# A change to a kernel

A Trainium2 kernel in raw Bass for eight cores. Each change is traced through the code before it is run; then its result is given, and at the end why.

## The inputs

From the reference program:

~~~python
D_MODEL = 1024
BATCH = 16
SEQ = 2048
DEPTH = 4
D_FF = 2816
FFN_RES_WEIGHT = 0.5
CONV_A_CH = 512
CONV_A_WIDTH = 31
CONV_B_CH = 512
CONV_B_WIDTH = 3
NSA_HEADS = 16
NSA_KV_GROUPS = 1
NSA_HEADS_PER_GROUP = NSA_HEADS // NSA_KV_GROUPS
HEAD_DIM = 64
CMP_BLOCK = 32
CMP_STRIDE = 16
CMP_HIDDEN = 128
SLC_BLOCK = 64
SLC_TOPK = 16
WINDOW = 512
Q_BLOCK = 128
POOL_WINDOWS = (2, 4, 8, 16)
POOL_GROUP_CH = 64
POOL_CH = len(POOL_WINDOWS) * POOL_GROUP_CH
REL_BUCKETS = 32
REL_MAX_DIST = 128
DN_ALPHA = (2 * DEPTH) ** 0.25
DN_BETA = (8 * DEPTH) ** -0.25
N_EVEN = (DEPTH + 1) // 2
N_ODD = DEPTH // 2
EVEN_IN = 2 * CONV_A_CH + 3 * CONV_B_CH
EVEN_OUT = CONV_A_CH + CONV_B_CH
NSA_Q = NSA_HEADS * HEAD_DIM
KV_W = NSA_KV_GROUPS * HEAD_DIM
NSA_GATES = 3 * NSA_HEADS
ODD_IN = NSA_Q + 6 * KV_W + NSA_GATES + POOL_CH
ODD_OUT = NSA_Q + POOL_CH
NEG_INF = -1e30
FORCE = 1e30
kernel_name = 'hybrid_conv_nsa_pool_macaron'
def setup_inputs(seed: int = 0) -> dict:
    key = jax.random.key(seed)
    keys = iter(jax.random.split(key, 40))
    def nrm(shape, scale):
        return jax.random.normal(next(keys), shape, jnp.float32) * scale
    D = D_MODEL
    return {
        'x': nrm((BATCH, SEQ, D), 1.0),
        'c': nrm((BATCH, D), 1.0),
        'ada_w': nrm((DEPTH, D, 9 * D), 0.2 * D ** -0.5),
        'ada_b': nrm((DEPTH, 9 * D), 0.02),
        'ln_g': 1.0 + nrm((DEPTH, 3, D), 0.02),
        'ln_b': nrm((DEPTH, 3, D), 0.02),
        'ffn_w_gate': nrm((DEPTH, 2, D, D_FF), D ** -0.5),
        'ffn_w_up': nrm((DEPTH, 2, D, D_FF), D ** -0.5),
        'ffn_w_down': nrm((DEPTH, 2, D_FF, D), DN_BETA * D_FF ** -0.5),
        'ev_w_in': nrm((N_EVEN, D, EVEN_IN), D ** -0.5),
        'ev_conv_a_w': nrm((N_EVEN, CONV_A_WIDTH, CONV_A_CH), CONV_A_WIDTH ** -0.5),
        'ev_conv_a_b': nrm((N_EVEN, CONV_A_CH), 0.02),
        'ev_norm_a_g': 1.0 + nrm((N_EVEN, CONV_A_CH), 0.02),
        'ev_norm_a_b': nrm((N_EVEN, CONV_A_CH), 0.02),
        'ev_conv_b_w': nrm((N_EVEN, CONV_B_WIDTH, CONV_B_CH), CONV_B_WIDTH ** -0.5),
        'ev_w_out': nrm((N_EVEN, EVEN_OUT, D), DN_BETA * EVEN_OUT ** -0.5),
        'od_w_in': nrm((N_ODD, D, ODD_IN), D ** -0.5),
        'od_cmp_pe_k': nrm((N_ODD, CMP_BLOCK, HEAD_DIM), 0.1),
        'od_cmp_pe_v': nrm((N_ODD, CMP_BLOCK, HEAD_DIM), 0.1),
        'od_cmp_w1_k': nrm((N_ODD, CMP_BLOCK * HEAD_DIM, CMP_HIDDEN), (CMP_BLOCK * HEAD_DIM) ** -0.5),
        'od_cmp_w2_k': nrm((N_ODD, CMP_HIDDEN, HEAD_DIM), CMP_HIDDEN ** -0.5),
        'od_cmp_w1_v': nrm((N_ODD, CMP_BLOCK * HEAD_DIM, CMP_HIDDEN), (CMP_BLOCK * HEAD_DIM) ** -0.5),
        'od_cmp_w2_v': nrm((N_ODD, CMP_HIDDEN, HEAD_DIM), CMP_HIDDEN ** -0.5),
        'od_pool_w': nrm((N_ODD, len(POOL_WINDOWS), POOL_GROUP_CH, POOL_GROUP_CH), POOL_GROUP_CH ** -0.5),
        'od_pool_scale': 1.0 + nrm((N_ODD, POOL_CH), 0.1),
        'od_w_out': nrm((N_ODD, ODD_OUT, D), DN_BETA * ODD_OUT ** -0.5),
        'rel_bias': nrm((REL_BUCKETS, NSA_HEADS), 0.5),
    }
~~~

## The kernel

This version passes the check below. Parts that the changes do not touch are left out, as marked.

~~~python
import heapq
import math
import numpy as np
import concourse.bass as bass
import concourse.mybir as mybir
from concourse.bass_utils import run_bass_kernel_spmd
F32 = mybir.dt.float32
BF16 = mybir.dt.bfloat16
AF = mybir.ActivationFunctionType
ALU = mybir.AluOpType
AX = mybir.AxisListType
D = 1024
S = 2048
NT = S // 128
DFF = 2816
NJ = DFF // 128
DEPTH = 4
NST = 3 * DEPTH
# ... lines 19 to 40 left out
        self.eng, self.fns, self.dur, self.prio, self.preds, self.nbytes = eng, fns, dur, prio, preds, nbytes
        self.cost = 1.0
class Prog:
# ... lines 44 to 52 left out
        self.ops = []
# ... lines 54 to 57 left out
        self.psum = nc.alloc_psum_tensor("psum", [128, 4096], F32)
    def _handle(self, space, name, shape, dt, off):
        key = (space, off, tuple(shape), str(dt))
# ... lines 61 to 70 left out
    def tile(self, name, shape, dt, off, space="sb"):
        n = int(np.prod(shape[1:])) * (2 if dt == BF16 else 4)
        h = self._handle(space, name, shape, dt, off)
        lo, hi = off, off + n
        deps, keep = set(), []
        for t in self.live[space]:
            segs, hit = [], False
            for a, b in t.segs:
                if a < hi and lo < b:
                    hit = True
                    if a < lo:
                        segs.append((a, lo))
                    if hi < b:
                        segs.append((hi, b))
                else:
                    segs.append((a, b))
            if hit:
                deps |= t.frontier()
                t.segs = segs
                t.dead = True
            if t.segs:
                keep.append(t)
        t = Tile(h, deps, [(lo, hi)])
        keep.append(t)
        self.live[space] = keep
        return t
# ... lines 97 to 101 left out
    def op(self, eng, dur, fns, r=(), w=(), prio=None, after=(), nbytes=0):
# ... lines 103 to 143 left out
    def dma(self, q, out, in_, nbytes, r=(), w=(), prio=None, after=(), transpose=False, cost=1.0, **kw):
        if transpose:
            f = lambda e: e.dma_start_transpose(out=out, in_=in_)
        else:
            f = lambda e: e.dma_start(out=out, in_=in_, **kw)
        i = self.op(q, 4.1e-6 * nbytes if transpose else 0.0, f, r, w, prio, after, nbytes)
        self.ops[i].cost = cost
        return i
# ... lines 152 to 161 left out
    def schedule(self):
        ops = self.ops
# ... lines 164 to 179 left out
        while True:
# ... lines 181 to 193 left out
            while f and f[0][0] <= best:
                _, i = heapq.heappop(f)
                heapq.heappush(rd, (ops[i].prio, i))
            _, i = heapq.heappop(rd)
# ... lines 198 to 220 left out
    def emit(self):
        nc, ops = self.nc, self.ops
        E = {"pe": nc.tensor, "act": nc.scalar, "dve": nc.vector, "pool": nc.gpsimd, "sp": nc.sync}
        sems, idx = [], {}
        for e in ("pe", "act", "dve", "pool"):
            idx[e] = len(sems)
            sems.append(nc.alloc_semaphore("s_" + e))
        base = {}
        for q, n in self.NSLOT.items():
            base[q] = len(sems)
            for j in range(n):
                sems.append(nc.alloc_semaphore("d_%s%d" % (q, j)))
# ... lines 233 to 235 left out
        last = [None] * n
# ... lines 237 to 239 left out
        for i in self.order:
            o = ops[i]
            e, eng = o.eng, E[o.eng]
# ... lines 243 to 261 left out
            for _, p in need:
                q = ops[p]
                if sn[q.slot] < q.cnt:
                    waits.append((q.slot, q.cnt))
                    np.maximum(sn, q.vc, out=sn)
            for s, c in waits[:0:-1]:
                eng.wait_ge(sems[s], c)
# ... lines 269 to 296 left out
class Ring:
    def __init__(self, P, name, shape, dt, off, n, space="sb"):
        self.P, self.name, self.shape, self.dt, self.n, self.space = P, name, shape, dt, n, space
        size = int(np.prod(shape[1:])) * (2 if dt == BF16 else 4)
        size = (size + 31) // 32 * 32
        self.offs = [off + i * size for i in range(n)] if not isinstance(off, (list, tuple)) else list(off)
        self.n = len(self.offs)
        self.i = 0
    def next(self):
        o = self.offs[self.i]
# ... lines 307 to 312 stand in the diff
            [(1, 0, 0), (1, 0, 1), (1, 2, 0), (1, 2, 1)]]
for _p in range(1, 6):
    for _k in (1, 0, 2):
        MODBANKS.append([(2 * _p + q // 2, _k, q % 2) for q in range(4)])
class Build:
    def __init__(self, stages=NST):
        self.nstages = stages
        nc = self.nc = bass.Bass("TRN2", target_bir_lowering=False)
        self.P = Prog(nc)
        self.inputs()
        self.common()
        self.gate = ()
        self.prologue()
        self.marks = []
        for s in range(stages):
            l, sub = divmod(s, 3)
# ... lines 329 to 338 left out
        return self.nc.dram_tensor(name, list(shape), F32, kind="ExternalInput").ap()
    def dint(self, name, shape, dt=F32):
        return self.P.dram(self.nc.dram_tensor(name, list(shape), dt, kind="Internal").ap())
    def mm(self, mms, r, w, dur=None, prio=None, after=(), part=0):
        if part and len(mms) > part:
            for i in range(0, len(mms), part):
                m = mms[i:i + part]
                self.mm(m, r, w, dur and dur * len(m) / len(mms), prio, after)
            return self.lastpe
        fns = []
        tot = 0.0
        for (o, l, rh, st, sp) in mms:
            fns.append(lambda e, o=o, l=l, rh=rh, st=st, sp=sp: e.matmul(o, l, rh, start=st, stop=sp, skip_group_check=True))
        if dur is None:
            n = 1
            for d in mms[0][2].shape[1:]:
                n *= d
            dur = len(mms) * max((n + 5) / 2400.0, 0.025)
        self.lastpe = self.P.op("pe", dur, fns, r, w, prio, after)
        return self.lastpe
# ... lines 359 to 365 left out
    def tt(self, out, in0, in1, op, r, w, n, eng="dve", rate=None, prio=None):
        rate = rate or (1.06e-3 if eng == "dve" else 2.2e-3)
        return self.P.op(eng, 0.15 + n * rate, lambda e: e.tensor_tensor(out=out, in0=in0, in1=in1, op=op), r, w, prio)
    def ts(self, out, in0, s1, s2, op0, op1, r, w, n, eng="dve", rate=1.06e-3, prio=None):
        if op1 is None:
            f = lambda e: e.tensor_scalar(out=out, in0=in0, scalar1=s1, scalar2=None, op0=op0)
        else:
            f = lambda e: e.tensor_scalar(out=out, in0=in0, scalar1=s1, scalar2=s2, op0=op0, op1=op1)
        return self.P.op(eng, 0.15 + n * rate, f, r, w, prio)
    def stt(self, out, in0, sc, in1, op0, op1, r, w, n, eng="dve", prio=None):
        return self.P.op(eng, 0.16 + n * 1.09e-3 + (1.1e-3 * n if eng == "pool" else 0), lambda e: e.scalar_tensor_tensor(out=out, in0=in0, scalar=sc, in1=in1, op0=op0, op1=op1), r, w, prio)
    def cp(self, out, in_, r, w, n, eng="dve", rate=1.1e-3, prio=None):
        if eng == "act":
            return self.P.op("act", 0.172 + n * 0.833e-3, lambda e: e.copy(out=out, in_=in_), r, w, prio)
        return self.P.op(eng, 0.15 + n * rate, lambda e: e.tensor_copy(out=out, in_=in_), r, w, prio)
    def ms(self, ap, val, w, eng="pool", n=64):
        return self.P.op(eng, 0.1 + n * 1e-3, lambda e: e.memset(ap, val), (), w)
    def bank(self, b, n=1):
        return self.P.tile("ps", (128, 512 * n), F32, b * 2048, "ps")
    def inputs(self):
        d = self.din
        self.x_d = d("x", (2, S, D))
# ... lines 388 to 392 left out
        self.wgu_d = d("wgu", (8, NJ, 128, 2048))
# ... lines 394 to 418 left out
        self.tabM_t = nc.dram_tensor("tabM", [16, 128, 384], BF16, kind="Internal")
        self.tabM = self.P.dram(self.tabM_t.ap())
        self.out = self.P.dram(nc.dram_tensor("out", [2, S, D], F32, kind="ExternalOutput").ap())
# ... lines 422 to 428 stand in the diff
        o = BASE + 161792
        self.xin = Ring(P, "xin", (128, D), F32, o, 3); o += 3 * 4096
        self.zr = Ring(P, "z", (128, D), F32, o, 3); o += 3 * 4096
        self.hbr = Ring(P, "hb", (128, D), BF16, o, 2); o += 2 * 2048
        self.vo = {}
        for n in ("G", "A1", "A0", "lg", "lb"):
            self.vo[n] = o
# ... lines 436 to 440 left out
        self.smtop = o
# ... lines 442 to 461 stand in the diff
        return c
    def mod_g(self, bank, psb):
        ps = psb()
        yield from self.mod_mms(bank, ps)
        c = self.mod_load(bank)
        self.tt(c[:, 0:512], ps[:, 0:512], c[:, 0:512], ALU.add, [ps, c], [c], 512)
# ... lines 468 to 493 stand in the diff
        P.dma("sp", x[0:33, 0:16], self.rbx_d[:, :], 2112, w=[(x, 0)])
        P.dma("sp", x[0:33, 16:400], self.ohp_d[:, :], 50688, w=[(x, 1)])
        for h8 in range(2):
            r = self.xin.next()
            rb = r[0:33, :].rearrange("p (h n) -> p h n", h=8)
            self.cp(rb, x[0:33, h8 * 8:h8 * 8 + 8].unsqueeze(2).to_broadcast([33, 8, 128]), [x], [r], 1024)
            for h in range(0, 8, 2):
                t = self.hbr.next()
                for i in range(2):
                    ps = psb()
                    self.mm([(ps[:, 0:384], rb[:, h + i, :], x[0:33, 16:400], True, True)], [r, x], [ps], dur=0.7)
                    self.cp(t[:, i * 384:(i + 1) * 384], ps[:, 0:384], [ps], [(t, i)], 384, "act")
                h0 = h8 * 8 + h
                P.dma("sp", self.tabM[h0:h0 + 2].rearrange("h p n -> p h n"), t[:, 0:768].rearrange("p (h n) -> p h n", h=2), 128 * 1536,
                      r=[t], w=[(self.tabM, h0)])
        yield
    def prologue(self):
        P = self.P
        cT = self.P.tile("cT", (128, 8, 2), F32, BASE + 59392)
        zpad = P.tile("zpad", (128, 4, 32), BF16, BASE + 59392 + 64)
        P.dma("sp", cT[:], self.cT_d.rearrange("(k p) b -> p k b", p=128), 8192, w=[cT])
        self.ms(self.condT[:], 0.0, [self.condT], "dve")
        self.act(self.condT[:, :, 0:2], cT[:], AF.Silu, [cT], [self.condT], 16)
        self.ms(zpad[:], 0.0, [zpad], "pool", 128)
# ... lines 518 to 545 stand in the diff
            t = self.P.tile("v" + n, (128, D), F32, self.vo[n])
            self.P.dma("sp", t[:], self.vecd[s, ty, b:b + 1, :].to_broadcast([128, D]), 128 * 4096,
                       r=[(self.vecd, (s, ty, 0)), (self.vecd, (s, ty, 1))], w=[t])
            v[n] = t
        return v
    def wo_load(self, s, b, wo, src, n):
        g = self.vecs(s, b, ("G",), (0,))["G"]
        for c in range(n):
# ... lines 554 to 567 stand in the diff
        P = self.P
        gt = b * NT + t
        rows = slice(t * 128, (t + 1) * 128)
        x = self.xin.next()
        src = self.x_d[b, rows, :] if s == 0 else self.xs[b, rows, :]
        P.dma("sp", x[:], src, 128 * 4096, r=[(self.xs, gt)], w=[x])
        z = self.zr.next()
        sm = self.sm.next()
        acc = (lambda k: dict(accum_out=sm[:, k:k + 1])) if norm == "act" else (lambda k: {})
        for h in range(2):
            hs = slice(h * 512, (h + 1) * 512)
# ... lines 579 to 590 left out
        if norm == "act":
# ... lines 592 to 596 left out
            self.tt(sm[:, 2:3], sm[:, 6:7], sm[:, 5:6], ALU.subtract, [(sm, 5), (sm, 6)], [(sm, 1)], 1)
# ... lines 598 to 601 left out
            P.op("dve", 0.2, lambda e: e.bn_aggr(out=sm[:, 0:2], in_=st[:].rearrange("p (a c) -> p a c", a=2)), [st], [(sm, 0)])
            P.op("dve", 0.15, lambda e: e.tensor_scalar_add(out=sm[:, 2:3], in0=sm[:, 1:2], scalar1=EPS), [(sm, 0)], [(sm, 1)])
# ... lines 604 to 614 stand in the diff
                self.stt(hb[:, h], z[:, h], rs, v["A0"][:, h], ALU.mult, ALU.add, [(z, i), (sm, 2), v["A0"]], [(hb, i)], D // parts)
            P.dma("sp", self.hs[(s + 1) % 2][b, rows, :], hb[:], 128 * 2048, r=[hb], w=[(self.hs[(s + 1) % 2], gt)])
        for i, h in enumerate(hf):
            self.stt(x[:, h], x[:, h], rs, v["lb"][:, h], ALU.mult, ALU.add, [(x, i), (sm, 2), v["lb"]], [(x, i)], D // parts)
        if last:
# ... lines 620 to 627 stand in the diff
        P = self.P
        fi = 2 * l + f
# ... lines 630 to 642 stand in the diff
        NA = 18
        wd = None
        for blk in range(4):
            b = blk // 2
            if blk % 2 == 0:
# ... lines 648 to 659 stand in the diff
                if k not in ats:
                    ats[k] = P.tile("act", (128, {0: 12, 12: NA - 12, NA: NJ - NA}[k], 1024), BF16, ACT_O + k * 2048)
                return ats[k], j - k
# ... lines 663 to 670 stand in the diff
                for u in range(2):
                    for q in range(2):
# ... lines 673 to 679 stand in the diff
                    sg = sgr.next()
                    self.act(sg[:], pss[0, q][:], AF.Silu, [pss[0, q]], [sg], 512)
                    self.tt(ta[:, ja, q * 512:(q + 1) * 512], sg[:], pss[1, q][:], ALU.mult, [sg, pss[1, q]], [(ta, (ja, q))], 512)
                if blk == 0 and j in (6, 9, 12, 15):
                    if wd is None:
                        wd = P.tile("wd", (128, NJ, D), BF16, WD_O)
                    c0 = (j - 6) * 2
                    c1 = min(NJ, c0 + 6)
                    P.dma("pool", wd[:, c0:c1, :], self.w_down[l, f, c0 * 128:c1 * 128, :].rearrange("(c p) d -> p c d", p=128),
# ... lines 689 to 702 stand in the diff
                if j >= 1:
                    while mods and next(mods[0], 1) == 1:
                        mods.pop(0)
            for mg in mods:
# ... lines 707 to 713 stand in the diff
                    for c0 in range(0, NJ, 6):
                        c1 = min(NJ, c0 + 6)
                        self.mm([(y[:], at(j)[0][:, at(j)[1], t * 128:(t + 1) * 128], wd[:, j, h * 512:(h + 1) * 512], j == 0, j == NJ - 1) for j in range(c0, c1)],
                                [(at(j)[0], (at(j)[1], t // 4)) for j in range(c0, c1)] + [(wd, c0)], [y])
                    return y
                self.ln_tail(s, b, t0 + t, yfn, v)
    def wcast(self, fi, j):
        if fi < 8 and j < NJ:
            wb = self.wb[fi % 2]
            self.P.dma("pool", wb[j], self.wgu_d[fi, j], 128 * 8192, w=[(wb, j)], after=self.gate)
    def even(self, s, jl):
        P = self.P
        P.boost = 0
        o = BASE
        hTr = Ring(P, "hTe", (128, 8, 512), BF16, o, 2); o += 16384
# ... lines 729 to 766 left out
        for gg in (1, 0, 3, 4, 2):
# ... lines 768 to 774 left out
        for g8 in range(8):
# ... lines 776 to 780 left out
            hT = hTr.next()
# ... lines 782 to 785 left out
            for c in range(4):
                th = Cc = M = CB = None
                for gg in (1, 0, 3, 4, 2):
                    ps = pr.next()
# ... lines 790 to 797 stand in the diff
                    elif gg == 0:
                        self.stt(U[:, c, :], th[:], 1.0, ps[:], ALU.add, ALU.mult, [th, ps], [(U, c)], 512)
                    elif gg == 3:
                        Cc = Ccr.next()
                        self.cp(Cc[:], ps[:], [ps], [Cc], 512, "act")
                    elif gg == 4:
# ... lines 804 to 818 left out
            for sh in range(4):
                c0 = g * 512 + 4 - sh
# ... lines 821 to 844 left out
            for x in range(2):
                pb = yb.next()
# ... lines 847 to 857 left out
            for t in range(4):
                tc = slice(t * 128, (t + 1) * 128)
                def yfn(h):
                    y = yb.next()
                    hs = slice(h * 512, (h + 1) * 512)
# ... lines 863 to 868 left out
    def odd(self, s, jl):
        P = self.P
        win = self.od_w_in[jl]
        o = BASE
# ... lines 873 to 879 stand in the diff
        bP = P.tile("biasP", (128, 4, 4, 128), BF16, o); o += 4096
        bD = P.tile("biasD", (128, 4, 4, 128), BF16, o); o += 4096
        assert o <= BASE + 59392
# ... lines 883 to 888 left out
        c1 = P.tile("c1", (128, 4), F32, o); o += 32
# ... lines 890 to 895 left out
        wg = P.tile("wg", (128, 8, 48), BF16, o); o += 768
# ... lines 897 to 920 left out
        for _ in range(2):
            ks2.append(P.tile("ksT", (128, S), BF16, o)); o += 4096
            kw2.append(P.tile("kwT", (128, S), BF16, o)); o += 4096
            vs2.append(P.tile("vsw", (128, NT, 2, 65), BF16, o)); o += 4160
# ... lines 925 to 927 left out
        for _ in range(2):
            kc2.append([P.tile("kcT", (128, 128), BF16, o + i * 256) for i in range(2)]); o += 512
            vc2.append(P.tile("vcx", (128, 97), BF16, o)); o += 224
# ... lines 931 to 936 left out
        misc1 = Ring(P, "po", (128, 512), F32, [2048 * i for i in (6, 7)], 2, "ps")
        misc4 = Ring(P, "po", (128, 512), F32, [2048 * i for i in (4, 5, 6, 7)], 4, "ps")
        Sr = Ring(P, "pS", (128, 1024), F32, [0, 4096], 2, "ps")
        pvr = Ring(P, "pv", (128, 512), F32, [8192, 10240], 2, "ps")
        col = lambda c0, n: win[:, c0:c0 + n].rearrange("(k p) n -> p k n", p=128)
        for (d0, c0, n) in ((0, 1024, 128), (128, 1152, 64), (192, 1280, 64)):
            P.dma("pool", wA[:, :, d0:d0 + n], col(c0, n), 1024 * n * 4, w=[(wA, d0)])
        for (d0, c0) in ((0, 1216), (64, 1344)):
            P.dma("pool", wV[:, :, d0:d0 + 64], col(c0, 64), 1024 * 256, w=[(wV, d0)])
        P.dma("pool", wu[:], col(1456, 256), 1 << 20, w=[wu])
        def loads1():
# ... lines 948 to 958 left out
            for b in range(2):
                self.ms(uh2[b][:, :, 0, :], 0.0, [(uh2[b], -1)], "dve", 32)
            self.ms(shb[64:96, :], 0.0, [shb], "dve", 64)
            P.dma("pool", shb[64:81, :], self.shiftbig_d[:, :], 16864, w=[shb])
            P.dma("pool", idb[:], self.ident_d[:, :], 65536, w=[idb])
            for b in range(2):
                for i in range(2):
                    self.ms(kc2[b][i][:], 0.0, [(kc2[b][i], 0), (kc2[b][i], 1)], "dve", 40)
# ... lines 967 to 978 stand in the diff
            for b in range(2):
                self.ms(vs2[b][:, :, :, 64:65], 1.0, [(vs2[b], -1)], "pool", 32)
                self.ms(ks2[b][64:96, :], 0.0, [(ks2[b], "x0")], "pool", 2048)
                self.ms(kw2[b][64:128, :], 0.0, [(kw2[b], "x0")], "pool", 2048)
                P.dma("pool", ks2[b][96:128, :], self.bi_d[:, :], 262144, w=[(ks2[b], "x1")])
            self.ms(wbd[:], 0.0, [wbd], "dve", 256)
            for gi in range(4):
                hh, cc = gi % 2, gi // 2
                P.dma("pool", wbd[hh * 64:(hh + 1) * 64, cc, hh * 64:(hh + 1) * 64], self.od_pool_w[jl, gi], 16384, r=[], w=[wbd])
            P.dma("sp", psc[:], self.od_pool_scale[jl], 1024, w=[psc])
            P.dma("sp", cor[:], self.corrw_d[:, :, :], 16384, w=[cor])
        def loads3():
# ... lines 991 to 994 left out
            P.dma("sp", bb[:], self.bbig_d[:, :], 32768, w=[bb], after=g)
            P.dma("sp", idf[:], self.ident_d[:, :], 65536, w=[idf], after=g)
        def w1_piece(i, ring):
            w = ring.next()
            P.dma("pool", w[:], self.od_w1[jl, :, i * 8:(i + 1) * 8, :], 128 * 4096, w=[w])
            return w
        state = {}
# ... lines 1002 to 1008 stand in the diff
            gs = slice(g * 512, (g + 1) * 512)
            for ch in range(2):
                ps = ring.next()
                self.mm([(ps[:], wA[:, k, ch * 128:(ch + 1) * 128], hT[:, k, :], k == 0, k == 7) for k in range(8)], [wA, hT], [ps], part=2)
                if ch == 0:
                    self.cp(kvc[:, gs], ps[:], [ps], [(kvc, g)], 512, prio=len(P.ops) - 600)
# ... lines 1015 to 1018 left out
            for t in range(4):
                self.mm([(ps[:, t * 128:(t + 1) * 128], hT[:, k, t * 128:(t + 1) * 128], wV[:, k, :], k == 0, k == 7) for k in range(8)],
                        [wV, hT], [(ps, t)], dur=8 * 0.06, part=4)
            self.cp(vs[:, g * 4:g * 4 + 4, :, 0:64], ps[:].rearrange("p (t a d) -> p t a d", t=4, a=2), [ps, (vs, -1)], [(vs, g)], 512, prio=len(P.ops) - 600)
            uh = uh2[b]
            ps = ring.next()
            for c in range(2):
                self.mm([(ps[:, c * 32:(c + 1) * 32], wu[:, k, c * 128:(c + 1) * 128], hT[:, k, :].rearrange("p (a t) -> p a t", a=2)[:, :, 240:256], k == 0, k == 7)
                         for k in range(8)], [wu, hT], [(ps, c)], dur=8 * 0.025)
            self.cp(uh[:, :, 2 * g + 1:2 * g + 3, :], ps[:, 0:64].rearrange("p (c a t) -> p c a t", c=2, a=2), [ps], [(uh, g)], 64, prio=len(P.ops) - 600)
# ... lines 1029 to 1036 stand in the diff
                pa, pb = p0[:, 0:128], p1[:, 0:128]
                pr_ = [p0, p1]
            pp = (pa, pb)
            wring = w1r if b else Ring(P, "w1", (128, 8, 128), BF16, list(w1r.offs) + [w1o, w1o + 2048], 4)
            for i in range(4):
                w = w1_piece(i, wring)
                for j in range(2):
                    ms = []
                    for l8 in range(4 * j, 4 * j + 4):
                        l = i * 8 + l8
                        for r in range(2):
                            R = slice(r * 64, (r + 1) * 64)
                            ms.append((pp[r][:, 0:127], w[R, l8, :], kvc[R, l:l + 2017:16], l == 0, l == 31))
                    if b == 0:
                        for l8 in range(4 * j, 4 * j + 4):
                            l = i * 8 + l8
                            for r in range(2):
                                R = slice(r * 64, (r + 1) * 64)
                                ms.append((pp[r][:, 127:128], w[R, l8, :], peT[R, l:l + 1], False, l == 31))
                    self.mm(ms, [w, kvc, peT], pr_, dur=4 * 0.06)
            for r in range(2):
                if b == 0:
                    self.cp(c1[:, r:r + 1], pp[r][:, 127:128], pr_, [(c1, r)], 1)
                xh, th, hd = xhr.next(), thr.next(), hid.next()
                self.ts(xh[:, 0:127], pp[r][:, 0:127], c1[:, r:r + 1], None, ALU.add, None, pr_ + [(c1, r)], [xh], 127)
                self.act(th[:, 0:127], xh[:, 0:127], AF.Tanh, [xh], [th], 127, scale=0.5)
                self.stt(hd[:, 0:127], th[:, 0:127], 1.0, xh[:, 0:127], ALU.add, ALU.mult, [th, xh], [hd], 127)
                po = ring.next()
                if r == 0:
                    self.mm([(po[0:64, 0:127], w2k[:], hd[:, 0:127], True, True)], [w2k, hd], [po])
                    for x in kc:
                        self.ts(x[0:64, 0:127], po[0:64, 0:127], 0.5, None, ALU.mult, None, [po], [(x, 0)], 127)
                else:
                    self.mm([(po[0:127, 0:64], hd[:, 0:127], w2v[:], True, True)], [w2v, hd], [po])
                    self.ts(vc[0:127, 0:64], po[0:127, 0:64], 0.5, None, ALU.mult, None, [po], [(vc, 0)], 64)
        def qgroup(b, gr, slot, ring):
            if ("hT", b, gr // 2) not in state:
                hT = hTr.next()
                self.load_hT(s, b, gr // 2 * 4, 4, hT[:], hT)
                state["hT", b, gr // 2] = hT
            hT = state["hT", b, gr // 2]
            c0 = (gr % 2) * 256
            cs = slice(c0, c0 + 256)
            q = qt[slot]
            if gr < 4 and slot in dirty:
                dirty.remove(slot)
                self.ms(q[96:128], 0.0, [(q, 0), (q, 1), (q, "s0"), (q, "s1")], "dve", 1100)
# ... lines 1084 to 1091 stand in the diff
                        self.act(qo, qi, AF.Copy, [ps], [(q, c // 4)], 512, scale=0.125, prio=len(P.ops) - 600)
                    else:
                        self.ts(qo, qi, 0.125, None, ALU.mult, None, [ps], [(q, c // 4)], 512, prio=len(P.ops) - 600)
            ps = ring.next()
# ... lines 1096 to 1148 left out
        def evac_fn(b, Q, st, v, need_q):
            AHEAD = 600
            def evac(br, qb, hg, po, pv):
                half, par = divmod(hg, 2)
                hs = slice(4 * half, 4 * half + 4)
# ... lines 1154 to 1159 left out
                pb = len(P.ops) - AHEAD
# ... lines 1161 to 1195 left out
                def yfn(h):
                    yh = misc1.next()
                    hs = slice(h * 512, (h + 1) * 512)
                    for c0 in range(0, 10, 2):
                        self.mm([(yh[:], y[:, c, qs] if c < 2 else oc[:, c - 2, :], wo[:, (c + 8) % 10, hs], c == 0, c == 9) for c in range(c0, c0 + 2)],
                                [y, oc, wo], [yh])
                    return yh
                self.ln_tail(s, b, qb, yfn, v, "dve", 600, 2, True)
# ... lines 1204 to 1209 stand in the diff
        def attention(b, v):
            ks, kw, vs, kc, vc = ks2[b], kw2[b], vs2[b], kc2[b], vc2[b]
# ... lines 1212 to 1236 left out
            LOOK, AHEAD = 2, 600
            def begin(qb):
                st[qb] = dict(acc=self.zr.next(), ih=ihr.next() if qb >= 8 else None)
            def emit_S(si):
# ... lines 1241 to 1247 left out
                ms = []
                for p, (hg, kb, first, last) in enumerate(parts):
                    half, par = divmod(hg, 2)
                    hs = slice(4 * half, 4 * half + 4)
# ... lines 1252 to 1282 left out
            for si, (br, qb, parts) in enumerate(steps):
# ... lines 1284 to 1291 left out
                for p, (hg, kb, first, last) in enumerate(parts):
# ... lines 1293 to 1298 left out
                    self.mm([(pv[:, i, :], pt[:, p * 512 + i * 128:p * 512 + (i + 1) * 128], vap, first and i == 0, last and i == 3)
                             for i in range(4)], [pt] + vr, [po], dur=4 * (nv + 5) / 2400.0, prio=len(P.ops) - AHEAD)
                    if last:
                        evac(br, qb, hg, po, pv)
        for g in (1, 2, 3, 0):
# ... lines 1304 to 1318 stand in the diff
    large = 16 + (np.log(nf / np.float32(16)) / np.float32(math.log(128 / 16)) * np.float32(16)).astype(np.int32)
    return np.where(n < 16, n, np.minimum(large, 31))
def struct_consts():
# ... lines 1322 to 1336 left out
    jl = np.arange(128)[:, None]
# ... lines 1338 to 1348 left out
        for sp in range(64):
# ... lines 1350 to 1375 left out
def make_in_maps(inputs, ncores=8):
# ... lines 1377 to 1383 left out
    for bank, chunks in enumerate(MODBANKS):
        for q, (s, kind, hf) in enumerate(chunks):
            l, sub = divmod(s, 3)
# ... lines 1387 to 1407 left out
    col = lambda a: f(a).reshape(2, 4, 128).transpose(0, 2, 1)
# ... lines 1409 to 1437 left out
~~~

## The check

Each version is built for the chip and then run in the instruction-level simulator with its race detector on. The run must end, and the outputs must be finite and agree with the reference within bounds. A version can fail by a data race, a semaphore race, a deadlock, NaN or inf, wrong values, a read of memory that it has not written, or a refusal by the build. The simulator fills memory that was never written with NaN and refuses most reads of bytes that still belong to an earlier tile.

## Change 1, to the kernel above

~~~diff
--- before.py
+++ after.py
@@ -307,6 +307,7 @@
         self.i = (self.i + 1) % self.n
         return self.P.tile(self.name, self.shape, self.dt, o, self.space)
 BASE = 16512
+ACT_O, WD_O = BASE + 59392, BASE + 59392 + 45056
 TOP = 229344
 MODBANKS = [[(0, 0, 0), (0, 0, 1), (0, 1, 0), (0, 1, 1)],
             [(1, 1, 0), (1, 1, 1), (0, 2, 0), (0, 2, 1)],
@@ -422,7 +423,7 @@
         self.xs = self.dint("xs", (2, S, D))
         self.hs = [self.dint("hs%d" % i, (2, S, D), BF16) for i in range(2)]
         self.wb = [self.dint("wb%d" % i, (NJ, 128, 2048), BF16) for i in range(2)]
-        self.vecd = self.dint("vecd", (NST, 3, 2, D))
+        self.vecd = self.dint("vecd", (NST, 5, 2, D))
         self.ustk = self.dint("ustk", (2, 512, 32 + S), BF16)
     def common(self):
         P = self.P
@@ -442,20 +443,20 @@
         assert o <= TOP, o
         self.ms(self.mh[:, 0:1], -0.5, [self.mh], "dve")
         self.wa = Ring(P, "wa", (128, 4, 512), BF16, BASE + 149504, 3)
-    def mod_mms(self, bank, ps):
+    def mod_mms(self, bank, ps, ring=None):
         for k in range(8):
-            wa = self.wa.next()
+            wa = (ring or self.wa).next()
             self.P.dma("pool", wa[:], self.ada_p[bank, k].rearrange("p (q n) -> p q n", q=4), 128 * 8192, w=[wa], after=self.gate)
             self.mm([(ps[q * 32:(q + 1) * 32, :], self.condT[:, k, :], wa[:, q, :], k == 0, k == 7) for q in range(4)],
                     [wa, self.condT], [ps], dur=0.26)
             yield
-    def vec_store(self, t, c0, bank, kinds):
+    def vec_store(self, t, c0, bank, kinds, ty=None):
         for q, (s, kind, hf) in enumerate(MODBANKS[bank]):
             if s >= NST or kind not in kinds:
                 continue
-            ty = (2, 1, 0)[kind]
-            self.P.dma("sp", self.vecd[s, ty, :, hf * 512:(hf + 1) * 512], t[q * 32:q * 32 + 2, c0:c0 + 512], 4096,
-                       r=[t], w=[(self.vecd, (s, ty, hf))])
+            y = (2, 1, 0)[kind] if ty is None else ty
+            self.P.dma("sp", self.vecd[s, y, :, hf * 512:(hf + 1) * 512], t[q * 32:q * 32 + 2, c0:c0 + 512], 4096,
+                       r=[t], w=[(self.vecd, (s, y, hf))])
     def mod_load(self, bank):
         c = self.xin.next()
         self.P.dma("sp", c[:], self.modc[bank], 128 * 4096, w=[c])
@@ -468,26 +469,43 @@
         self.stt(c[:, 0:512], c[:, 0:512], 1.0, c[:, 512:1024], ALU.add, ALU.mult, [c], [c], 512)
         self.vec_store(c, 0, bank, (2,))
         yield
-    def mod_sc(self, bank, psb, mixed=False):
-        n = 64 if mixed else 128
-        z = self.zr.next()
+    def mod_scale(self, bank, psb, z, mixed=False):
         ps = psb()
         yield from self.mod_mms(bank, ps)
         c = self.mod_load(bank)
         self.tt(z[:, 0:512], ps[:, 0:512], c[:, 0:512], ALU.add, [ps, c], [z], 512)
-        self.stt(c[:, 512:1024], z[:, 0:512], 1.0, c[:, 512:1024], ALU.add, ALU.mult, [z, c], [c], 512)
+        self.ts(z[:, 0:512], z[:, 0:512], 1.0, None, ALU.add, None, [z], [z], 512)
+        self.tt(c[:, 512:1024], z[:, 0:512], c[:, 512:1024], ALU.mult, [z, c], [c], 512)
         self.vec_store(c, 512, bank, (1, 2))
+        if mixed:
+            self.vec_store(z, 0, bank, (1,), 3)
         yield
+    def mod_shift(self, bank, psb, z, mixed=False):
+        n = 64 if mixed else 128
         ps = psb()
-        yield from self.mod_mms(bank + 1, ps)
-        c = self.mod_load(bank + 1)
+        yield from self.mod_mms(bank, ps)
+        c = self.mod_load(bank)
         self.tt(z[:, 512:1024], ps[:, 0:512], c[:, 0:512], ALU.add, [ps, c], [z], 512)
-        self.stt(c[0:n, 512:1024], z[0:n, 0:512], 1.0, c[0:n, 512:1024], ALU.add, ALU.mult, [z, c], [c], 512)
+        if mixed:
+            self.vec_store(z, 512, bank, (0,), 4)
+        self.tt(c[0:n, 512:1024], z[0:n, 0:512], c[0:n, 512:1024], ALU.mult, [z, c], [c], 512)
         self.tt(c[0:n, 512:1024], z[0:n, 512:1024], c[0:n, 512:1024], ALU.add, [z, c], [c], 512)
         if mixed:
             self.stt(c[64:128, 512:1024], z[64:128, 512:1024], 1.0, c[64:128, 512:1024], ALU.add, ALU.mult, [z, c], [c], 512)
-        self.vec_store(c, 512, bank + 1, (0, 2))
+        self.vec_store(c, 512, bank, (0, 2))
         yield
+    def mod_sc(self, bank, psb):
+        z = self.zr.next()
+        yield from self.mod_scale(bank, psb, z)
+        yield from self.mod_shift(bank + 1, psb, z)
+    def mod_first(self, psb):
+        yield from self.mod_scale(1, psb, self.zr.next(), True)
+    def mod_second(self, psb):
+        z = self.zr.next()
+        self.ms(z[:, 0:512], 0.0, [z], "dve", 512)
+        for hf in range(2):
+            self.P.dma("sp", z[hf * 32:hf * 32 + 2, 0:512], self.vecd[1, 3, :, hf * 512:(hf + 1) * 512], 4096, r=[(self.vecd, (1, 3, hf))], w=[z])
+        yield from self.mod_shift(2, psb, z, True)
     def tables(self, psb):
         P = self.P
         x = self.xin.next()
@@ -518,28 +536,36 @@
         for b in range(2):
             P.dma("sp", self.ustk[b, :, 0:32].rearrange("(c p) t -> p c t", p=128), zpad[:], 32768, r=[zpad], w=[(self.ustk, (b, -1))])
         ps = self.bank(4)
-        for _ in self.mod_mms(0, ps):
-            pass
+        marks = []
+        for _ in self.mod_mms(0, ps, Ring(P, "wa0", (128, 4, 512), BF16, WD_O, 8)):
+            marks.append(self.lastpe)
+        self.gate = (marks[3],)
+        self.late = (marks[5],)
         c = self.mod_load(0)
         self.tt(c[:, 0:512], ps[:, 0:512], c[:, 0:512], ALU.add, [ps, c], [c], 512)
         self.tt(c[:, 0:512], c[:, 0:512], c[:, 512:1024], ALU.add, [c], [c], 512)
         self.vec_store(c, 0, 0, (0, 1))
-    def init_vecs(self, b, offs):
+    def init_vecs(self, s, b, types, offs):
         v = {}
-        for n, ty, o in zip(("A1", "A0"), (1, 2), offs):
+        for n, ty, o in zip(("A1", "A0"), types, offs):
             t = self.P.tile("i" + n, (128, D), F32, o)
-            self.P.dma("sp", t[:], self.vecd[0, ty, b:b + 1, :].to_broadcast([128, D]), 128 * 4096,
-                       r=[(self.vecd, (0, ty, 0)), (self.vecd, (0, ty, 1))], w=[t], after=self.gate)
+            self.P.dma("sp", t[:], self.vecd[s, ty, b:b + 1, :].to_broadcast([128, D]), 128 * 4096,
+                       r=[(self.vecd, (s, ty, 0)), (self.vecd, (s, ty, 1))], w=[t], after=self.gate)
             v[n] = t
         return v
-    def init_h(self, b, t, v):
+    def init_h(self, s, b, t, v, xr=None, hr=None, eng="dve"):
         P = self.P
-        x = self.xin.next()
-        P.dma("sp", x[:], self.x_d[b, t * 128:(t + 1) * 128, :], 128 * 4096, w=[x], after=self.gate)
-        hb = self.hbr.next()
-        self.tt(x[:], x[:], v["A1"][:], ALU.mult, [x, v["A1"]], [x], 1024)
-        self.tt(hb[:], x[:], v["A0"][:], ALU.add, [x, v["A0"]], [hb], 1024)
-        P.dma("sp", self.hs[0][b, t * 128:(t + 1) * 128, :], hb[:], 128 * 2048, r=[hb], w=[(self.hs[0], b * NT + t)])
+        x = (xr or self.xin).next()
+        g = b * NT + t
+        rows = slice(t * 128, (t + 1) * 128)
+        if s == 0:
+            P.dma("sp", x[:], self.x_d[b, rows, :], 128 * 4096, w=[x], after=self.gate)
+        else:
+            P.dma("sp", x[:], self.xs[b, rows, :], 128 * 4096, r=[(self.xs, g)], w=[x], after=self.gate)
+        hb = (hr or self.hbr).next()
+        self.tt(x[:], x[:], v["A1"][:], ALU.mult, [x, v["A1"]], [x], 1024, eng)
+        self.tt(hb[:], x[:], v["A0"][:], ALU.add, [x, v["A0"]], [hb], 1024, eng)
+        P.dma("sp", self.hs[s][b, rows, :], hb[:], 128 * 2048, r=[hb], w=[(self.hs[s], g)])
     def vecs(self, s, b, names, types):
         v = {}
         for n, ty in zip(names, types):
@@ -554,14 +580,14 @@
             x = self.xin.next()
             self.P.dma("sp", x[:], src[c * 128:(c + 1) * 128, :], 128 * 4096, w=[x])
             self.tt(wo[:, c, :], x[:], g[:], ALU.mult, [x, g], [(wo, c)], 1024, "pool")
-    def ln_vecs(self, s, b, gate=True):
+    def ln_vecs(self, s, b, gate=True, nxt=True):
         v = self.vecs(s, b, ("G",), (0,)) if gate else {}
-        if s + 1 < self.nstages:
+        if s + 1 < self.nstages and nxt:
             v.update(self.vecs(s + 1, b, ("A1", "A0"), (1, 2)))
         l, sub = divmod(s, 3)
         for n, src in (("lg", self.ln_g), ("lb", self.ln_b)):
             t = self.P.tile("v" + n, (128, D), F32, self.vo[n])
-            self.P.dma("sp", t[:], src[l, sub:sub + 1, :].to_broadcast([128, D]), 128 * 4096, w=[t])
+            self.P.dma("sp", t[:], src[l, sub:sub + 1, :].to_broadcast([128, D]), 128 * 4096, w=[t], after=self.gate if s == 0 else ())
             v[n] = t
         return v
     def ln_tail(self, s, b, t, yfn, v, norm="act", ahead=60, parts=1, folded=False):
@@ -604,11 +630,12 @@
         P.op("pool", 0.6, lambda e: e.tensor_tensor(out=sm[:, 3:4], in0=sm[:, 2:3], in1=self.mh[:, 0:1], op=ALU.pow), [(sm, 1), self.mh], [(sm, 2)])
         mu, rs = sm[:, 0:1], sm[:, 3:4]
         last = s == self.nstages - 1
-        hb = None if last else self.hbr.next()
+        noh = last or "A1" not in v
+        hb = None if noh else self.hbr.next()
         hf = [slice(i * D // parts, (i + 1) * D // parts) for i in range(parts)]
         for i, h in enumerate(hf):
             self.stt(x[:, h], z[:, h], mu, v["lg"][:, h], ALU.subtract, ALU.mult, [z, (sm, 0), v["lg"]], [(x, i)], D // parts)
-        if not last:
+        if not noh:
             for i, h in enumerate(hf):
                 self.stt(z[:, h], z[:, h], mu, v["A1"][:, h], ALU.subtract, ALU.mult, [z, (sm, 0), v["A1"]], [(z, i)], D // parts)
             for i, h in enumerate(hf):
@@ -620,8 +647,12 @@
             P.dma("sp", self.out[b, rows, :], x[:], 128 * 4096, r=[x], w=[(self.out, gt)])
         else:
             P.dma("sp", self.xs[b, rows, :], x[:], 128 * 4096, r=[x], w=[(self.xs, gt)])
-    def load_hT(self, s, b, t0, n, dst, key=None):
+    def load_hT(self, s, b, t0, n, dst, key=None, step=None):
         H = self.hs[s % 2]
+        if step:
+            for i in range(0, n, step):
+                self.load_hT(s, b, t0 + i, step, dst[:, :, i * 128:(i + step) * 128], (key[0], (key[1], i)))
+            return
         self.P.dma("sp", dst, H[b, t0 * 128:(t0 + n) * 128, :], n * 128 * 2048,
                    r=[(H, b * NT + t) for t in range(t0, t0 + n)], w=[key], transpose=True)
     def ffn(self, s, l, f):
@@ -630,13 +661,12 @@
         hTr = Ring(P, "hT", (128, 8, 1024), BF16, BASE, 2)
         wgr = Ring(P, "wgu", (128, 2, 8, 128), BF16, BASE + 32768, 5)
         sgr = Ring(P, "sg", (128, 512), F32, BASE + 53248, 3)
-        ACT_O, WD_O = BASE + 59392, BASE + 59392 + 45056
         gub = Ring(P, "gu", (128, 512), F32, [0, 2048, 4096, 6144], 4, "ps")
         yb = Ring(P, "y", (128, 512), F32, [8192 + 2048 * i for i in range(4)], 4, "ps")
         wb = self.wb[fi % 2]
         yn = lambda: yb.next()
-        plan = {0: [[self.mod_sc(1, yn, True)], [self.tables(yn)], [self.mod_sc(3, yn)], []],
-                2: [[self.mod_g(5, yn)], [self.mod_sc(6, yn)], [self.mod_g(8, yn)], []],
+        plan = {0: [[self.mod_first(yn)], [], [self.mod_second(yn)], [self.mod_sc(3, yn)]],
+                2: [[self.mod_g(5, yn)], [], [self.mod_sc(6, yn)], [self.mod_g(8, yn), self.tables(yn)]],
                 3: [[], [self.mod_sc(9, yn)], [self.mod_g(11, yn)], []],
                 5: [[], [self.mod_sc(12, yn)], [self.mod_g(14, yn)], []],
                 6: [[], [self.mod_sc(15, yn)], [self.mod_g(17, yn)], []]}.get(s, [[], [], [], []])
@@ -648,12 +678,16 @@
                 v = None
             t0 = (blk % 2) * 8
             if s == 0 and blk == 0:
-                v0 = self.init_vecs(0, (self.vo["A1"], self.vo["A0"]))
+                v0 = self.init_vecs(0, 0, (1, 2), (self.vo["A1"], self.vo["A0"]))
+                xr = Ring(P, "x0", (128, D), F32, ACT_O + 24576, 5)
+                hr = Ring(P, "h0", (128, D), BF16, WD_O + 32768, 4)
                 for t in range(8):
-                    self.init_h(0, t, v0)
+                    self.init_h(0, 0, t, v0, xr, hr, "pool" if t % 4 == 1 else "dve")
             hT = hTr.next()
             for q in range(2):
-                self.load_hT(s, b, t0 + 4 * q, 4, hT[:, :, q * 512:(q + 1) * 512], (hT, q))
+                self.load_hT(s, b, t0 + 4 * q, 4, hT[:, :, q * 512:(q + 1) * 512], (hT, q), 1 if s + blk == 0 else 4)
+                if s + blk + q == 0:
+                    late = [self.late] * 2 + [(len(P.ops) - 1,)] * 3
             ats = {}
             def at(j):
                 k = 0 if j < 12 else 12 if j < NA else NA
@@ -663,8 +697,11 @@
             mods = list(plan[blk])
             for j in range(NJ):
                 wg = wgr.next()
-                if s == 0:
-                    P.dma("pool", wg[:], self.wgu_d[fi, j].rearrange("p (u k n) -> p u k n", u=2, k=8), 128 * 8192, w=[wg])
+                if s == 0 or fi == 1 and blk < 2:
+                    P.dma("pool", wg[:], self.wgu_d[fi, j].rearrange("p (u k n) -> p u k n", u=2, k=8), 128 * 8192, w=[wg],
+                          after=late[j] if s + blk == 0 and j < 5 else ())
+                    if fi and blk:
+                        P.dma("sp", wb[j].rearrange("p (u k n) -> p u k n", u=2, k=8), wg[:], 128 * 4096, r=[wg], w=[(wb, j)])
                 else:
                     P.dma("sp", wg[:], wb[j].rearrange("p (u k n) -> p u k n", u=2, k=8), 128 * 4096, r=[(wb, j)], w=[wg])
                 pss = {}
@@ -673,7 +710,7 @@
                         ps = gub.next()
                         pss[u, q] = ps
                         i = self.mm([(ps[:], wg[:, u, k, :], hT[:, k, q * 512:(q + 1) * 512], k == 0, k == 7) for k in range(8)],
-                                    [wg, (hT, q)], [ps])
+                                    [wg] + [(hT, (q, x)) for x in ((0, 1, 2, 3) if s + blk == 0 else (0,))], [ps])
                 self.gate = (i,)
                 ta, ja = at(j)
                 for q in range(2):
@@ -689,14 +726,16 @@
                           (c1 - c0) * 128 * 4096, w=[(wd, c0)], after=self.gate)
                 if s == 0:
                     if blk == 0 and 8 <= j < 16:
-                        self.init_h(0, j, v0)
+                        self.init_h(0, 0, j, v0)
                     if blk == 1 and j < 16:
                         if j == 0:
-                            v0 = self.init_vecs(1, (ACT_O + NA * 2048, ACT_O + NA * 2048 + 4096))
-                        self.init_h(1, j, v0)
-                    if blk >= 2 and j % 4 == 0:
-                        self.wcast(1, (blk - 2) * 6 + j // 4)
-                elif blk >= 1 and j % 3 == 0 and (s + 1) % 3 != 1:
+                            v0 = self.init_vecs(0, 1, (1, 2), (ACT_O + NA * 2048, ACT_O + NA * 2048 + 4096))
+                        self.init_h(0, 1, j, v0)
+                    if blk == 3 and j < 16 and self.nstages > 1:
+                        if j == 0:
+                            v0 = self.init_vecs(1, 0, (3, 4), (ACT_O + NA * 2048, ACT_O + NA * 2048 + 4096))
+                        self.init_h(1, 0, j, v0)
+                elif blk >= 1 and j % 3 == 0 and ((s + 1) % 3 != 1 or s == 6):
                     self.wcast(fi + 1, (blk - 1) * 8 + j // 3)
                 elif blk >= 2 and j % 4 == 0:
                     self.wcast(fi + 1, (blk - 2) * 6 + j // 4)
@@ -707,7 +746,7 @@
                 for _ in mg:
                     pass
             if v is None:
-                v = self.ln_vecs(s, b)
+                v = self.ln_vecs(s, b, nxt=s + b > 0)
             for t in range(8):
                 def yfn(h):
                     y = yb.next()
@@ -790,8 +829,6 @@
                     n0 = gg * 512 + c * 128
                     i = self.mm([(ps[:], win[:, k, n0:n0 + 128], hT[:, k, :], k == 0, k == 7) for k in range(8)], [(win, gg), hT], [ps])
                     self.gate = (i,)
-                    if gg == 1 and g8 >= 1 and c in (0, 2):
-                        self.wcast(4 * jl + 1, 12 + (g8 - 1) * 2 + c // 2)
                     if gg == 1:
                         th = thr.next()
                         self.act(th[:], ps[:], AF.Tanh, [ps], [th], 512, scale=0.5)
@@ -873,7 +910,8 @@
         wA = P.tile("wA", (128, 8, 256), BF16, o); o += 4096
         wV = P.tile("wV", (128, 8, 128), BF16, o); o += 2048
         hTr = Ring(P, "hTo", (128, 8, 512), BF16, o, 2); o += 16384
-        wq = P.tile("wq", (128, 8, 1024), BF16, o); o += 16384
+        hT0 = Ring(P, "hTq", (128, 8, 512), BF16, o, 2)
+        wqo = o; o += 16384
         wu = P.tile("wu", (128, 8, 256), BF16, o); o += 4096
         w1r = Ring(P, "w1", (128, 8, 128), BF16, o, 2); o += 4096
         kvc = P.tile("kvcT", (128, S), BF16, o); o += 4096
@@ -967,12 +1005,14 @@
                 self.ms(vc2[b][:, 0:64], 0.0, [(vc2[b], 0)], "pool", 97)
                 self.ms(vc2[b][:, 64:65], 1.0, [(vc2[b], 0)], "pool", 1)
                 P.dma("pool", vc2[b][:, 65:97], self.ov_d[:, :], 16384, w=[(vc2[b], 0)])
-            P.dma("pool", wq[:], col(0, 1024), 1 << 22, w=[wq])
             for t, off in ((bD, 127), (bP, 255)):
                 for hg in range(4):
                     h0 = 8 * (hg // 2) + (hg % 2)
                     P.dma("sp", t[:, hg, :, :], self.skew(off + h0 * 49152, 383, 128), 262144 * 2, r=[self.tabM], w=[(t, hg)])
         def loads2():
+            wq = state["wq"] = P.tile("wq", (128, 8, 1024), BF16, wqo)
+            for c in range(0, 1024, 256):
+                P.dma("pool", wq[:, :, c:c + 256], col(c, 256), 1 << 20, w=[(wq, c)])
             P.dma("pool", wg[:], col(1408, 48), 196608, w=[wg])
             self.cp(qt[1][64:96], qt[0][64:96], [(qt[0], "x")], [(qt[1], "x")], 4096, rate=0.3e-3)
             self.ms(qt[1][96:128], 0.0, [(qt[1], "s0"), (qt[1], "s1")], "dve", 1100)
@@ -1002,7 +1042,7 @@
         dirty = set()
         def kv(b, g, ring):
             ks, kw, vs = ks2[b], kw2[b], vs2[b]
-            hT = hTr.next()
+            hT = (hT0 if b == 0 and g in (1, 2) else hTr).next()
             self.load_hT(s, b, g * 4, 4, hT[:], hT)
             if g == 0:
                 state["hT", b, g] = hT
@@ -1029,8 +1069,8 @@
         def compress(b, ring):
             kc, vc = kc2[b], vc2[b]
             if ring is misc1:
-                ph = Sr.next()
-                pa, pb = ph[:, 0:128], ph[:, 512:640]
+                ph = ring.next()
+                pa, pb = ph[:, 0:128], ph[:, 256:384]
                 pr_ = [ph]
             else:
                 p0, p1 = ring.next(), ring.next()
@@ -1084,8 +1124,8 @@
             for c in range(0, 8, 2):
                 ps = ring.next()
                 for c2 in range(2):
-                    self.mm([(ps[:, c2 * 256:(c2 + 1) * 256], wq[:, k, (c + c2) * 128:(c + c2 + 1) * 128], hT[:, k, cs], k == 0, k == 7) for k in range(8)],
-                            [wq, hT], [(ps, c2)], part=4)
+                    self.mm([(ps[:, c2 * 256:(c2 + 1) * 256], state["wq"][:, k, (c + c2) * 128:(c + c2 + 1) * 128], hT[:, k, cs], k == 0, k == 7) for k in range(8)],
+                            [(state["wq"], c // 2 * 256), hT], [(ps, c2)], part=4)
                 for r in range(2):
                     qo, qi = q[0:64, r, c:c + 2, :], ps[r * 64:(r + 1) * 64].rearrange("p (c n) -> p c n", c=2)
                     if r == 0:
@@ -1204,6 +1244,8 @@
                 if b == 0 and qb < 10:
                     self.gate = (self.lastpe,)
                     self.wcast(4 * jl + 3, 12 + qb)
+                if b == 0 and qb == 14:
+                    compress(1, misc1)
                 if b == 0 and qb in (7, 9, 11, 13):
                     kv(1, {7: 1, 9: 2, 11: 3, 13: 0}[qb], misc1)
             return evac
@@ -1304,15 +1346,14 @@
             kv(0, g, misc4)
             if g == 1:
                 loads1()
-        loads2()
+            if g == 2:
+                loads2()
         compress(0, misc4)
         for b in range(2):
             if b:
                 self.wo_load(s, 1, wo, self.od_w_out[jl], 10)
             v = self.ln_vecs(s, b, False)
             attention(b, v)
-            if b == 0:
-                compress(1, misc1)
 def t5_bucket_np(dist):
     n = np.maximum(dist, 0)
     nf = np.maximum(n, 1).astype(np.float32)
~~~

### Trace

1. Hunks in order.
 - `ACT_O, WD_O` become module constants; `vecd` grows from 3 to 5 kinds.
 - `mod_mms` takes a ring. `vec_store` takes `ty`. `mod_sc` splits into `mod_scale` and `mod_shift`, with `mod_first` and `mod_second`.
 - The prologue uses ring `wa0` (8 slots at `WD_O`) and sets `self.gate` and `self.late`.
 - `init_vecs` and `init_h` take a stage, and `init_h` takes rings. `ln_vecs` gets `nxt`; `ln_tail` gets `noh`.
 - `load_hT` gets `step`. The ffn changes its plan, its `x0` and `h0` rings, the weight source for fi=1, and the hT keys.
 - `even` loses a `wcast`.
 - `odd`: ring `hT0` overlays wq, and wq loads in `loads2`.
 - `compress` with `misc1` uses one PSUM bank instead of two. `compress(1, misc1)` moves into evac at qb 14.

2. Space of the early rings. `wa0` is 8 × 4096 = 32768 at `WD_O`. `h0` is 4 × 2048 from `WD_O + 32768`, ending at 40960, inside wd's 45056 (`NJ * D * 2`). `x0` is 5 × 4096 from `ACT_O + 24576`, ending at 45056 = `WD_O`. The first act tile is 12 × 2048 = 24576 and stops where `x0` starts. The later act tiles and wd are made through `P.tile`, which takes `deps |= t.frontier()` from what they cover. No overlap is left unordered.

3. Is each scale and shift written before it is read? `mod_first` (blk 0) stores kind 1 of bank 1 as `vecd[1,1]` and raw 1+scale as `vecd[1,3]`, plus G of stage 0 from rows 64 and 96. Blk 0's G read follows, because `for mg in mods` drains first. `mod_second` (blk 2) memsets `z[:, 0:512]`, loads rows 0-1 and 32-33 from `vecd[1,3]`, and `mod_shift` writes `z[:, 512:1024]` whole, so no row is unwritten. It stores shift as `vecd[1,4]` and the folded value as `vecd[1,2]`. Blk 2's `ln_vecs` with b=1 reads `vecd[1,1]` and `[1,2]` after that drain.

4. Does batch 0 of stage 1 still get its h? With `nxt=s + b > 0` False at s=0, b=0, v lacks A1 and `noh` skips hs. In blk 3, j=0..15, `init_h(1, 0, j, v0)` reads `xs` with key g, written by blks 0 and 1, multiplies by `vecd[1,3]`, adds `vecd[1,4]`, and writes `hs[1]`: x·(1+scale)+shift. The 16 tiles are covered. v0 sits in the act tail at `NA * 2048`, retaken only at j=18, with dependencies.

5. hT keys. For s+blk=0, step 1 gives keys (q,0) to (q,3) and the matmul reads those four. Otherwise step 4 gives (q,0) only, and the matmul reads `(0,)`. They match. `late` has five entries, used for j<5.

6. FFN weights. For fi=1, blk 0 and blk 1 read `wgu_d`, and blk 1 also writes `wb[j]` for all 22 j under key (wb, j). Blks 2 and 3 read those keys. The `wcast` removed from `even` also served fi=5 at jl=1; `or s == 6` casts 5 with (blk-1)·8 + j//3, covering 0..23, clipped by `j < NJ`. All 22 pieces are there. fi=3 still splits 0..11 in s=3 and 12..21 in evac.

7. `tables` moves to s=2, blk 3. Its reader is `loads1` of the first odd stage, s=4. It is earlier in program order and tracked by `self.tabM`.

8. wq. `hT0` holds 2 × 8192 = 16384 at `wqo`, exactly wq's size. g=1 and g=2 use it; `loads2` runs after g=2 and builds wq over it, inheriting both tiles' readers. `qgroup` for b=0 group 0 takes `state["hT", b, 0]`, set only for g==0, which comes from `hTr`. The column keys 0, 256, 512, 768 match `c // 2 * 256` for c = 0, 2, 4, 6. Closed.

9. `compress(1, misc1)`, buffers. At qb 14, `kv(1, 0)` has been traced at qb 13, so all four kvc groups precede it. `ph` takes one misc1 bank and r=0's `po` the other. For r=1 the `ts` reading `pp[1]` comes before `ring.next()` returns `ph`'s bank, so `ph` is not retired early. `c1` was filled by b=0.

10. `compress(1, misc1)`, accumulation. Formerly `ph[:, 0:128], ph[:, 512:640]` on a 1024-column tile put r=0 and r=1 in different 2 KiB banks. Now `pa, pb = ph[:, 0:128], ph[:, 256:384]` on a (128, 512) fp32 tile lie at bytes 0 and 1024 of one bank. The list alternates r inside l: `ms.append((pp[r][:, 0:127], w[R, l8, :], ..., l == 0, l == 31))`. Is it safe to open both groups with start?

11. Run by hand on the M=128 outputs, all four quadrants.
 - (l=0, r=0, start): clears the bank's bits, writes pa, sets columns 0-126.
 - (l=0, r=1, start): the Trainium skill's PSUM page states that `first_mm` clears the written-bits over the whole 2 KiB bank and the quadrants written. pa's bits go clear; pb is written and set.
 - (l=1, r=0, no start): bits of pa are clear, so it overwrites. The l=0 product is lost.
 - (l=1, r=1): pb is set, so it adds.
 - l=2 to l=31: both add.
 pa therefore ends as the sum of l=1..31, and pb is complete. `skip_group_check=True` stands on every matmul, so no group check is expected to object. The b=0 call with misc4 uses two tiles p0 and p1 and is sound.

12. A second hazard is in the same lines. `R` is partitions 0-63 for r=0 and 64-127 for r=1: different row tiles writing one bank and quadrant. The PSUM page says such writes collide on the chip unless software orders them. Both sit in one PE op with nothing between. Whether the simulator's detector reports this same-engine pair is not shown.

13. Consequence. The wrong pa passes through tanh and w2k into `kc2[1]`, in both odd stages: one of 32 taps (64 of 2048 terms) is missing from every compressed key of batch 1. The values stay finite. Compressed scores shift, and top-k block choices for later query blocks can flip, so whole selected blocks change. The bound itself is not shown, and a loose one might absorb this.

14. Weighing. The lost l=0 term is certain on every schedule, since the matmuls sit in one list in program order. The row-tile collision is possible as a reported race but less sure in the simulator. The other hunks close. The forecast is finite outputs for batch 1 that differ from the reference beyond the bound.

Verdict before the run: it gives wrong values (chance of passing: 16 in 100).

### Result

The version failed with a data race.

~~~text
PsumBankConflict: PSUM bank conflict (core 0): PE WRITE(psum) and the earlier PE WRITE(psum) both use PSUM bank 6, partitions 0-31, and nothing orders them: the earlier instruction is PE instruction #22255 and engine PE is only synchronized with PE instructions through #22222. PSUM collision: two Tensor Engine matmuls from different row tiles (stationary operands at SBUF partitions 0 and 64, tiling mode 64x128) write the same PSUM bank quadrant (partitions 0-127 and 0-127) without ordering. The PE array runs different row tiles of one tiling mode concurrently; on trn2 this is NRT error 1004 (PSUM_COLLISION) at 4 or more fp32 columns per matmul and silently wrong sums at 1-2 columns.
Prior Instruction I-31023 :  PE Matmult wait:S[s_dve]>=3390 out=[dt.float32@psum_set+3072:[[4096, 128], [1, 127]]] in=[dt.bfloat16@kvcT_100_134_set:[[2048, 64], [16, 127]], dt.bfloat16@w1_139_173_set:[[1024, 64], [1, 128]]] start_tensor_calc=True stop_tensor_calc=False tile_size=(64, 128) tile_position=(0, 0) 
Current Instruction I-31024 :  PE Matmult out=[dt.float32@psum_set+3328:[[4096, 128], [1, 127]]] in=[dt.bfloat16@kvcT_100_134_set+131072:[[2048, 64], [16, 127]], dt.bfloat16@w1_139_173_set+65536:[[1024, 64], [1, 128]]] start_tensor_calc=True stop_tensor_calc=False tile_size=(64, 128) tile_position=(64, 0) 
~~~

## Trying a fix

Step 12 found it: I-31023 writes `pa` at psum byte 3072 from partition 0, I-31024 `pb` at 3328 from partition 64, both in bank 6. The two sums need a bank each. `po` then reuses `p0`'s bank, so the r=1 `ts` must name only `p1`.

~~~diff
--- before.py
+++ after.py
@@ -1069,12 +1069,7 @@
         def compress(b, ring):
             kc, vc = kc2[b], vc2[b]
-            if ring is misc1:
-                ph = ring.next()
-                pa, pb = ph[:, 0:128], ph[:, 256:384]
-                pr_ = [ph]
-            else:
-                p0, p1 = ring.next(), ring.next()
-                pa, pb = p0[:, 0:128], p1[:, 0:128]
-                pr_ = [p0, p1]
+            p0, p1 = ring.next(), ring.next()
+            pa, pb = p0[:, 0:128], p1[:, 0:128]
+            pr_ = [p0, p1]
             pp = (pa, pb)
             wring = w1r if b else Ring(P, "w1", (128, 8, 128), BF16, list(w1r.offs) + [w1o, w1o + 2048], 4)
@@ -1099,5 +1094,5 @@
                     self.cp(c1[:, r:r + 1], pp[r][:, 127:128], pr_, [(c1, r)], 1)
                 xh, th, hd = xhr.next(), thr.next(), hid.next()
-                self.ts(xh[:, 0:127], pp[r][:, 0:127], c1[:, r:r + 1], None, ALU.add, None, pr_ + [(c1, r)], [xh], 127)
+                self.ts(xh[:, 0:127], pp[r][:, 0:127], c1[:, r:r + 1], None, ALU.add, None, [pr_[r], (c1, r)], [xh], 127)
                 self.act(th[:, 0:127], xh[:, 0:127], AF.Tanh, [xh], [th], 127, scale=0.5)
                 self.stt(hd[:, 0:127], th[:, 0:127], 1.0, xh[:, 0:127], ALU.add, ALU.mult, [th, xh], [hd], 127)
~~~

With `misc1` the sums take banks 6 and 7, so neither row tiles nor start flags meet. The first `po` retires `p0` after its `ts` is traced, the second retires `p1` after its own. No bank is added: `ph` and `po` already took both. What remains open is the compress work inside attention, whose scratch rings stand in left-out lines, and the values of the other hunks, which the race hid. Passing is likely. Chance of passing: 80 in 100.

The patched version passed the check.

The run confirms the separate banks, though it was not on a chip; the patch cures the fault. It gives up the one-bank layout and keeps the call at qb 14. "psum byte 3072" is wrong: 3072 and 3328 are fp32 columns, and bank 6 starts at byte 12288. That `ts` "must name only `p1`" rests on left-out lines of `op`, untested. The `cp` still names `pr_`, harmless with `misc4`'s four slots.

## Why change 1 failed

The rule comes from the message and the Trainium skill's PSUM page alike: different row tiles of one tiling mode may not write the same bank and quadrant at once, and software must order them. Before the change, `ph[:, 0:128], ph[:, 512:640]` on an `Sr` tile put the halves 2048 bytes apart, in two banks. A chip would be harmed: the page measures error 1004 at four or more fp32 columns, and each matmul here has 127.

The trace in hindsight. Step 12 named this very pair, then left open whether the detector reports it, and step 14 ranked it below the lost term as "less sure in the simulator". The check lists a race detector, and the printed list places l=0, r=0 directly before l=0, r=1 with no wait between them. The collision is thus certain in program structure and is met at the second matmul, before any wrong value reaches an output. Step 14's forecast of finite but wrong outputs, and with it the verdict's kind of failure, was therefore false.

Step 11's overwrite follows from the zero region that it cites, but no run shows it. The patched version lacks this fault too, because `p0` and `p1` are different banks.

To carry over. When a change moves two matmul groups into one PSUM bank, check the stationary operands' start partitions: 64-partition operands at partitions 0 and 64 are different row tiles, and in one tiling mode their writes to a quadrant that both use collide unless something orders them, even on one engine. Where the groups are interleaved, check also whether the second group's start clears the first group's written-bits.
